# Tensor queue: the two-turn loop that selects "stream" and then "close" becomes direct branches between the same blocks

A Trainium2 kernel in Tile, reviewed for correctness before it was run.

## The reference

~~~python
import numpy as np
def setup_inputs():
    B, N = 8, 2176
    return {
        "a": np.random.randn(B, N, N).astype(np.float32),
        "b": np.random.randn(B, N, N).astype(np.float32),
    }
def reference(a, b):
    prod = np.matmul(a, b)
    traces = np.diagonal(prod, axis1=1, axis2=2).sum(axis=-1)
    return traces.astype(np.float32)
import numpy as _np_drawn
_drawn = setup_inputs
def setup_inputs():
    _np_drawn.random.seed(228853995)
    return _drawn()
~~~

## The kernel before

This version passed the check below.

~~~python
from contextlib import ExitStack
import concourse.bass as bass
import concourse.tile as tile
from concourse import mybir
from concourse.ordered_engine_set import OrderedEngineSet
from concourse._compat import with_exitstack
class Counted:
    def __init__(self, nc, name):
        self.sem, self.count = nc.alloc_semaphore(name), 0
    def by(self, ins, n=1):
        ins.then_inc(self.sem, n)
        self.count += n
        return self.count
@with_exitstack
def tile_matmul_trace_kernel(
    ctx: ExitStack,
    tc: tile.TileContext,
    a: bass.AP,
    b: bass.AP,
    out: bass.AP,
):
    nc = tc.nc
    P = 128
    BATCH, N, N2 = a.shape
    assert N == N2 and N % P == 0
    NT = N // P
    SIX, FIVE = 6, 5
    TWICE = 2 * SIX
    assert TWICE + FIVE == NT
    LAST = BATCH - 1
    FIRST = 2
    bf16 = mybir.dt.bfloat16
    f32 = mybir.dt.float32
    MUL, ADD = mybir.AluOpType.mult, mybir.AluOpType.add
    SLOTS = 3
    ON_TENSOR, TAKEN, CLOSE = 4, 3, 6
    SHARE = N - ON_TENSOR * P
    def sbuf(name, shape, dtype):
        return nc.alloc_sbuf_tensor(name, shape, dtype).ap()
    def psum(name, shape):
        return nc.alloc_psum_tensor(name, shape, f32).ap()
    at = sbuf("at", [P, NT, N], bf16)
    a_six = sbuf("a_six", [P, TWICE, N], bf16)
    rows_b = sbuf("rows_b", [P, NT, N], bf16)
    five, b_six = rows_b[:, 0:FIVE, :], rows_b[:, FIVE:, :]
    identity32 = sbuf("identity32", [P, P], f32)
    identity16 = sbuf("identity16", [P, P], bf16)
    ones = sbuf("ones", [P, 1], f32)
    sums = sbuf("sums", [P, TAKEN * BATCH], f32)
    late = sbuf("late", [P, 8], f32)
    ends = sbuf("ends", [P, 2], f32)
    diagonal = sbuf("diagonal", [P, P], bf16)
    result = sbuf("result", [P, BATCH], f32)
    slots = [psum(f"aT{k}", [P, 8, P]) for k in range(SLOTS)]
    trace_ps = psum("trace", [P, 4 * P])[:, 0:P]
    total = psum("total", [P, 4 * P])[0:1, 0:TAKEN * BATCH]
    groups = [(0, SIX, FIVE), (SIX * P, SIX, FIVE + SIX), (TWICE * P, FIVE, 0)]
    def tiles_of(rows, start, m):
        words = rows.bitcast(f32)
        dst = at[:, :, start:start + P * m].rearrange("q v (p r) -> q v p r", r=m)
        pairs, singles = [], []
        for first, bm, v in groups:
            if bm % 2 == 0:
                for t in range(bm // 2):
                    pairs.append((v + 2 * t, first // 2 + t, bm // 2))
            else:
                singles += [(v + r, first + r, bm) for r in range(bm)]
        for v, c0, step in pairs:
            yield (
                [(f32, r, words[:, r, c0:c0 + step * (P - 1) + 1:step]) for r in range(m)],
                dst[:, v:v + 2, :, :],
                lambda ps: ps[:, 0:m, :].bitcast(bf16).rearrange("q r (p s) -> q s p r", s=2),
            )
        each = 16 // m
        for at0 in range(0, len(singles), each):
            some = singles[at0:at0 + each]
            yield (
                [
                    (bf16, n * m + r, rows[:, r, c0:c0 + step * (P - 1) + 1:step])
                    for n, (_, c0, step) in enumerate(some) for r in range(m)
                ],
                dst[:, some[0][0]:some[0][0] + len(some), :, :],
                lambda ps, k=len(some): ps.bitcast(bf16).rearrange("q a b -> q (a b)")[
                    :, 0:k * m * P
                ].rearrange("q (n r p) -> q n p r", r=m, p=P),
            )
    six_tiles = [
        t for g in range(2)
        for t in tiles_of(a_six[:, g * SIX:(g + 1) * SIX, :], g * SIX * P, SIX)
    ]
    five_tiles = list(tiles_of(five, TWICE * P, FIVE))
    tiles = five_tiles + six_tiles
    EACH, HEAD = len(tiles), len(five_tiles)
    NECK = HEAD + len(six_tiles) // 2
    on_vector = [n for n in range(EACH) if n % 4 == 3]
    on_scalar = [n for n in range(EACH) if n not in on_vector]
    assert HEAD - 1 in on_vector and on_scalar[-1] == EACH - 1
    UPTO_HEAD = 1 + on_vector.index(HEAD - 1)
    def flat(t):
        return t.rearrange("p r k -> p (r k)")
    def six(src):
        return src[0:TWICE * P, :].rearrange("(g p r) k -> p g (r k)", g=2, r=SIX)
    def rows_of(src, start, m, r0, r1):
        return src[start:start + P * m, :].rearrange("(p r) k -> p (r k)", r=m)[:, r0 * N:r1 * N]
    by_twos = "p (g r) k -> p g (r k)"
    class Piece:
        def __init__(self, v0, v1, lo=0, hi=N):
            self.v0, self.v1, self.lo, self.hi = v0, v1, lo, hi
            start, m, base = next(g for g in groups if g[2] <= v0 < g[2] + g[1])
            r0, r1 = v0 - base, v1 - base
            assert r1 <= m and (v1 - v0 == 1 or (lo, hi) == (0, N))
            self.dst = flat(rows_b[:, v0:v1, :])[:, lo:hi + (v1 - v0 - 1) * N]
            src = b[LAST, start:start + P * m, :].rearrange("(p r) k -> p (r k)", r=m)
            self.src = src[:, r0 * N + lo:(r1 - 1) * N + hi]
    END = NT - 1
    pieces = [
        Piece(0, 5), Piece(5, 9), Piece(9, 11), Piece(11, 13), Piece(13, 14), Piece(14, 15),
        Piece(15, 16), Piece(END, NT, 6 * P, N), Piece(END, NT, 2 * P, 6 * P), Piece(END, NT, 0, 2 * P),
    ]
    whole = [piece for piece in pieces if piece.v1 < NT]
    long, middle, short = pieces[len(whole):]
    def counted(name):
        return Counted(nc, name)
    def semaphore(name):
        return nc.alloc_semaphore(name)
    d_a6, d_a5, d_b6, d_b5 = (counted(f"load_{x}") for x in ("a6", "a5", "b6", "b5"))
    d_a12, d_row = counted("load_a12"), counted("load_row")
    d_late = [counted(f"late{n}") for n in range(len(pieces))]
    zeros, ready, rounded = counted("zeros"), counted("ready"), counted("rounded")
    moved, clear = semaphore("moved"), semaphore("clear")
    for_scalar, for_vector = semaphore("for_scalar"), semaphore("for_vector")
    free = [semaphore(f"free{k}") for k in range(SLOTS)]
    uses = [len(range(k, EACH, SLOTS)) for k in range(SLOTS)]
    landed = semaphore("landed")
    scalar_done, vector_done = counted("scalar_done"), counted("vector_done")
    product, added = counted("product"), counted("added")
    parts, summed, resulted = counted("parts"), counted("summed"), counted("resulted")
    stored = counted("stored")
    gp, act, sp, dve, pe = nc.gpsimd, nc.scalar, nc.sync, nc.vector, nc.tensor
    words = flat(b_six[:, 0:2 * FIRST, :].bitcast(f32))
    def fetch(count, dst, src):
        count.by(gp.dma_start(out=dst, in_=src), 16)
    for r, issuer in enumerate((act, sp)):
        load = issuer.dma_start(
            out=words[:, r * N:(r + 1) * N], in_=rows_of(a[0], TWICE * P, FIVE, r, r + 1),
        )
        tc.no_tile_sem_insts.add(load.ins.name)
        d_row.by(load, 16)
    tc.close()
    tc.compile()
    fetch(d_a5, flat(five[:, FIRST:, :]), rows_of(a[0], TWICE * P, FIVE, FIRST, FIVE))
    fetch(d_a6, a_six.rearrange(by_twos, g=2), six(a[0]))
    for k in range(SLOTS):
        sp.sem_inc(free[k], 1 + uses[k])
    sp.sem_inc(clear)
    for n in range(BATCH):
        sp.wait_ge(d_a5.sem, 16 * (n + 1))
        if n == 0:
            sp.wait_ge(rounded.sem, 1)
        sp.sem_inc(moved)
        sp.wait_ge(d_a6.sem, 16 * (n + 1))
        sp.sem_inc(moved)
        if n == LAST:
            sp.wait_ge(d_a12.sem, 16)
        sp.sem_inc(moved)
    for k, piece in enumerate(whole):
        sp.wait_ge(d_late[k].sem, 16)
        sp.sem_inc(landed, piece.v1 - piece.v0)
    for n in range(BATCH):
        if n == 0:
            gp.wait_ge(zeros.sem, 2)
            for t in (identity32, identity16):
                ready.by(gp.affine_select(
                    out=t, in_=t, compare_op=mybir.AluOpType.not_equal, fill=1.0, base=0,
                    pattern=[[-1, P]], channel_multiplier=1,
                ))
        else:
            gp.wait_ge(product.sem, 2 * n - 1)
            fetch(d_a5, flat(five), rows_of(a[n], TWICE * P, FIVE, 0, FIVE))
            gp.wait_ge(scalar_done.sem, n)
            if n < LAST:
                fetch(d_a6, a_six.rearrange(by_twos, g=2), six(a[n]))
            else:
                for g, load in enumerate((d_a6, d_a12)):
                    fetch(
                        load, flat(a_six[:, g * SIX:(g + 1) * SIX, :]),
                        rows_of(a[n], g * SIX * P, SIX, 0, SIX),
                    )
        gp.wait_ge(for_vector, len(on_vector) * n + UPTO_HEAD)
        if n < LAST:
            fetch(d_b5, flat(five), rows_of(b[n], TWICE * P, FIVE, 0, FIVE))
            if n:
                gp.wait_ge(product.sem, 2 * n)
            fetch(d_b6, b_six.rearrange(by_twos, g=2), six(b[n]))
            continue
        for k, piece in enumerate(pieces):
            if k == 1:
                gp.wait_ge(product.sem, 2 * n)
            fetch(d_late[k], piece.dst, piece.src)
    act.wait_ge(d_row.sem, 16 * FIRST)
    rounded.by(act.copy(out=flat(five[:, 0:FIRST, :]), in_=words))
    with nc.Fori(0, BATCH, engines=OrderedEngineSet([act.engine])):
        act.wait_ge(clear, 1).then_inc(clear, -1)
        for k, t in enumerate(on_scalar):
            _, dst, view = tiles[t]
            act.wait_ge(for_scalar, 1 + k)
            ins = act.copy(out=dst, in_=view(slots[t % SLOTS]))
            ins.then_inc(free[t % SLOTS] if t != on_scalar[-1] else scalar_done.sem, 1)
        act.wait_ge(for_scalar, len(on_scalar)).then_inc(for_scalar, -len(on_scalar))
    ready.by(dve.memset(ones, 1.0))
    for t in (identity32, identity16):
        zeros.by(dve.memset(t, 0.0))
    zeros.by(dve.memset(diagonal, 0.0))
    dve.memset(sums, 0.0)
    def multiply_reduce(x, y, acc, out=None):
        return dve.tensor_tensor_reduce(
            out=x if out is None else out, in0=x, in1=y, scale=1.0, scalar=0.0,
            op0=MUL, op1=ADD, accum_out=acc,
        )
    once = nc.alloc_register(dve.engine, "once")
    dve.reg_mov(once, 1)
    with nc.Fori(
        0, dve.snap(once, min_val=1, max_val=BATCH), engines=OrderedEngineSet([dve.engine]),
        hint_back_edge=True,
    ):
        for n in range(BATCH):
            for k, t in enumerate(on_vector):
                _, dst, view = tiles[t]
                if k == 0 and n:
                    dve.wait_ge(product.sem, 2 * n).then_inc(clear, 1)
                dve.wait_ge(for_vector, len(on_vector) * n + k + 1)
                ins = dve.tensor_copy(out=dst, in_=view(slots[t % SLOTS]))
                if t != on_vector[-1]:
                    ins.then_inc(free[t % SLOTS], 1)
                else:
                    vector_done.by(ins)
            dve.wait_ge(vector_done.sem, n + 1).then_inc(free[on_vector[-1] % SLOTS], 1)
            dve.wait_ge(scalar_done.sem, n + 1).then_inc(free[on_scalar[-1] % SLOTS], 1)
            if n == LAST:
                continue
            for k, (load, t, v0) in enumerate(((d_b5, five, 0), (d_b6, b_six, FIVE))):
                dve.wait_ge(load.sem, 16 * (n + 1))
                product.by(multiply_reduce(
                    flat(at[:, v0:v0 + t.shape[1], :]), flat(t), sums[:, TAKEN * n + k:TAKEN * n + k + 1],
                ))
        taken = TAKEN * LAST
        for k, piece in enumerate(pieces):
            if piece is middle:
                continue
            if piece is whole[-1]:
                dve.wait_ge(parts.sem, k)
                parts.by(dve.reduce_sum(
                    out=sums[:, taken:taken + 1], in_=late[:, 0:k], axis=mybir.AxisListType.X,
                ))
            place = {whole[-1]: 1, long: 2}.get(piece)
            if piece is short:
                acc = ends[:, 0:1]
            else:
                acc = late[:, k:k + 1] if place is None else sums[:, taken + place:taken + place + 1]
            end = piece.hi if piece is short else N - CLOSE * P if piece is long else SHARE
            dve.wait_ge(d_late[k].sem, 16)
            x, y = (t[:, piece.v0:piece.v1, piece.lo:end] for t in (at, rows_b))
            parts.by(multiply_reduce(x, y, acc))
        dve.wait_ge(added.sem, 1)
        parts.by(multiply_reduce(identity32, trace_ps, ends[:, 1:2], out=diagonal))
        dve.wait_ge(summed.sem, 1)
        resulted.by(dve.reduce_sum(
            out=result[:1, :], in_=total.rearrange("o (b n) -> o b n", n=TAKEN),
            axis=mybir.AxisListType.X,
        ))
    alone = OrderedEngineSet([pe.engine])
    with nc.Fori(0, 2, engines=alone) as turn:
        fork = nc.cur_bb
        pe.br_eq(turn, 1, on_true="close", on_false="stream")
        with nc.body("close", valid_engines=alone):
            last = on_scalar[-1] % SLOTS
            pe.wait_ge(free[last], 1 + uses[last])
            pe.matmul(trace_ps, diagonal, diagonal, start=True, stop=False)
            x, y = flat(at), flat(rows_b)
            with nc.Fori(SHARE, SHARE + END * N, N, engines=alone) as first:
                pe.wait_ge(landed, 1).then_inc(landed, -1)
                for c in range(ON_TENSOR):
                    block = bass.ds(first + c * P, P)
                    pe.matmul(trace_ps, x[:, block], y[:, block], start=False, stop=False)
            for k, piece in enumerate(pieces):
                if piece in (long, middle):
                    pe.wait_ge(d_late[k].sem, 16)
                    for c in range(N - CLOSE * P if piece is long else piece.lo, piece.hi, P):
                        block = slice(END * N + c, END * N + c + P)
                        ins = pe.matmul(
                            trace_ps, x[:, block], y[:, block],
                            start=False, stop=piece is middle and c + P == piece.hi,
                        )
            added.by(ins)
            pe.br("meet")
        with nc.body("stream", valid_engines=alone):
            pe.wait_ge(ready.sem, 3)
            with nc.Fori(0, BATCH, engines=alone, hint_back_edge=True):
                for n, (moves, _, _) in enumerate(tiles):
                    use, k = divmod(n, SLOTS)
                    ps = slots[k]
                    if n == 0:
                        pe.wait_ge(moved, 1)
                    if use:
                        pe.wait_ge(free[k], 1 + use)
                    else:
                        pe.wait_ge(free[k], 1 + uses[k]).then_inc(free[k], -uses[k])
                    if n == HEAD:
                        pe.wait_ge(moved, 2)
                    elif n == NECK:
                        pe.wait_ge(moved, 3).then_inc(moved, -3)
                    for dtype, place, src in moves:
                        if dtype == f32:
                            last = pe.transpose(ps[:, place, :], src, identity32)
                        else:
                            ps16 = ps.bitcast(bf16).rearrange("q a b -> q (a b)")
                            last = pe.transpose(ps16[:, place * P:(place + 1) * P], src, identity16)
                    last.then_inc(for_vector if n in on_vector else for_scalar, 1)
            pe.br("meet")
        nc.switch_bb("meet", parent=fork)
    pe.wait_ge(parts.sem, len(whole) + 2)
    pe.matmul(total, ones, sums, start=True, stop=False)
    pe.wait_ge(parts.sem, len(whole) + 4)
    summed.by(pe.matmul(total[:, TAKEN * LAST:TAKEN * LAST + 2], ones, ends, start=False, stop=True))
    sp.wait_ge(resulted.sem, 1)
    stored.by(sp.dma_start(
        out=out.rearrange("(a b) -> a b", a=1), in_=result[:1, :],
    ), 16)
    sp.wait_ge(stored.sem, 16)
_INS = ['a', 'b']
_OUTS = [((8,), 'float32')]
def kernel(**inputs):
    import numpy as _np
    import concourse.bacc as _bacc
    import concourse.tile as _tile
    from concourse import mybir as _mybir
    from concourse.bass_utils import run_bass_kernel_spmd as _run
    nc = _bacc.Bacc("TRN2", target_bir_lowering=False, num_devices=1)
    arrays, args = {}, []
    for name in _INS:
        a = _np.ascontiguousarray(inputs[name])
        if a.dtype.kind in "iu":
            a = a.astype(_np.int64)
        arrays[f"in_{name}_dram"] = a
        args.append(nc.dram_tensor(f"in_{name}_dram", a.shape, _mybir.dt.from_np(a.dtype), kind="ExternalInput").ap())
    for i, (shape, dtype) in enumerate(_OUTS):
        dt = _mybir.dt.from_np(_np.dtype(dtype))
        args.append(nc.dram_tensor(f"out_{i}_dram", shape, dt, kind="ExternalOutput").ap())
    with _tile.TileContext(nc) as tc:
        tile_matmul_trace_kernel(tc, *args)
    r = _run(nc, [arrays], core_ids=[0])
    got = tuple(r.results[0][f"out_{i}_dram"] for i in range(len(_OUTS)))
    return got[0]
~~~

## The change

The Tensor engine streams transposes for all eight batches, then closes the last batch by accumulating diagonal blocks into `trace_ps`. The earlier version put both bodies in a two-turn loop and chose one with `br_eq`, which keeps "close" ahead of "stream" in the program text. This version removes the loop counter, the compare and the back edge. Tensor branches to "stream", "stream" branches to "close", and "close" branches to "meet", which takes a register test and a loop edge off the path into the last matmuls.

~~~diff
--- before.py
+++ after.py
@@ -268,57 +268,56 @@
             out=result[:1, :], in_=total.rearrange("o (b n) -> o b n", n=TAKEN),
             axis=mybir.AxisListType.X,
         ))
     alone = OrderedEngineSet([pe.engine])
-    with nc.Fori(0, 2, engines=alone) as turn:
-        fork = nc.cur_bb
-        pe.br_eq(turn, 1, on_true="close", on_false="stream")
-        with nc.body("close", valid_engines=alone):
-            last = on_scalar[-1] % SLOTS
-            pe.wait_ge(free[last], 1 + uses[last])
-            pe.matmul(trace_ps, diagonal, diagonal, start=True, stop=False)
-            x, y = flat(at), flat(rows_b)
-            with nc.Fori(SHARE, SHARE + END * N, N, engines=alone) as first:
-                pe.wait_ge(landed, 1).then_inc(landed, -1)
-                for c in range(ON_TENSOR):
-                    block = bass.ds(first + c * P, P)
-                    pe.matmul(trace_ps, x[:, block], y[:, block], start=False, stop=False)
-            for k, piece in enumerate(pieces):
-                if piece in (long, middle):
-                    pe.wait_ge(d_late[k].sem, 16)
-                    for c in range(N - CLOSE * P if piece is long else piece.lo, piece.hi, P):
-                        block = slice(END * N + c, END * N + c + P)
-                        ins = pe.matmul(
-                            trace_ps, x[:, block], y[:, block],
-                            start=False, stop=piece is middle and c + P == piece.hi,
-                        )
-            added.by(ins)
-            pe.br("meet")
-        with nc.body("stream", valid_engines=alone):
-            pe.wait_ge(ready.sem, 3)
-            with nc.Fori(0, BATCH, engines=alone, hint_back_edge=True):
-                for n, (moves, _, _) in enumerate(tiles):
-                    use, k = divmod(n, SLOTS)
-                    ps = slots[k]
-                    if n == 0:
-                        pe.wait_ge(moved, 1)
-                    if use:
-                        pe.wait_ge(free[k], 1 + use)
+    fork = nc.cur_bb
+    pe.br("stream")
+    with nc.body("close", valid_engines=alone):
+        last = on_scalar[-1] % SLOTS
+        pe.wait_ge(free[last], 1 + uses[last])
+        pe.matmul(trace_ps, diagonal, diagonal, start=True, stop=False)
+        x, y = flat(at), flat(rows_b)
+        with nc.Fori(SHARE, SHARE + END * N, N, engines=alone) as first:
+            pe.wait_ge(landed, 1).then_inc(landed, -1)
+            for c in range(ON_TENSOR):
+                block = bass.ds(first + c * P, P)
+                pe.matmul(trace_ps, x[:, block], y[:, block], start=False, stop=False)
+        for k, piece in enumerate(pieces):
+            if piece in (long, middle):
+                pe.wait_ge(d_late[k].sem, 16)
+                for c in range(N - CLOSE * P if piece is long else piece.lo, piece.hi, P):
+                    block = slice(END * N + c, END * N + c + P)
+                    ins = pe.matmul(
+                        trace_ps, x[:, block], y[:, block],
+                        start=False, stop=piece is middle and c + P == piece.hi,
+                    )
+        added.by(ins)
+        pe.br("meet")
+    with nc.body("stream", valid_engines=alone):
+        pe.wait_ge(ready.sem, 3)
+        with nc.Fori(0, BATCH, engines=alone, hint_back_edge=True):
+            for n, (moves, _, _) in enumerate(tiles):
+                use, k = divmod(n, SLOTS)
+                ps = slots[k]
+                if n == 0:
+                    pe.wait_ge(moved, 1)
+                if use:
+                    pe.wait_ge(free[k], 1 + use)
+                else:
+                    pe.wait_ge(free[k], 1 + uses[k]).then_inc(free[k], -uses[k])
+                if n == HEAD:
+                    pe.wait_ge(moved, 2)
+                elif n == NECK:
+                    pe.wait_ge(moved, 3).then_inc(moved, -3)
+                for dtype, place, src in moves:
+                    if dtype == f32:
+                        last = pe.transpose(ps[:, place, :], src, identity32)
                     else:
-                        pe.wait_ge(free[k], 1 + uses[k]).then_inc(free[k], -uses[k])
-                    if n == HEAD:
-                        pe.wait_ge(moved, 2)
-                    elif n == NECK:
-                        pe.wait_ge(moved, 3).then_inc(moved, -3)
-                    for dtype, place, src in moves:
-                        if dtype == f32:
-                            last = pe.transpose(ps[:, place, :], src, identity32)
-                        else:
-                            ps16 = ps.bitcast(bf16).rearrange("q a b -> q (a b)")
-                            last = pe.transpose(ps16[:, place * P:(place + 1) * P], src, identity16)
-                    last.then_inc(for_vector if n in on_vector else for_scalar, 1)
-            pe.br("meet")
-        nc.switch_bb("meet", parent=fork)
+                        ps16 = ps.bitcast(bf16).rearrange("q a b -> q (a b)")
+                        last = pe.transpose(ps16[:, place * P:(place + 1) * P], src, identity16)
+                last.then_inc(for_vector if n in on_vector else for_scalar, 1)
+        pe.br("close")
+    nc.switch_bb("meet", parent=fork)
     pe.wait_ge(parts.sem, len(whole) + 2)
     pe.matmul(total, ones, sums, start=True, stop=False)
     pe.wait_ge(parts.sem, len(whole) + 4)
     summed.by(pe.matmul(total[:, TAKEN * LAST:TAKEN * LAST + 2], ones, ends, start=False, stop=True))
~~~

## The check

The check is the build for the chip, then a run in the instruction-level simulator with its race detector on. The run must end, and the outputs must be finite and agree with the reference within bounds. The ways it can end:

A. it passes
B. a data race: two accesses to the same memory (SBUF, PSUM or DRAM) that nothing orders
C. a semaphore race: a wait that different increments can meet, or an increment or clear that is not ordered with a wait and can change what the wait sees
D. deadlock or hang: instructions wait on each other for ever, whether the build finds the cycle, the simulator stops, or the run times out
E. NaN or inf turns up in an output or on the way
F. wrong values: finite, but they differ from the reference by more than the check allows
G. a read of memory that was never written or still holds another tile's data, or an access out of bounds
H. the build refuses the kernel: no space, an operand or instruction that the hardware rules do not allow, or a check of the builder such as low-precision accumulation
I. the chip stops the program with an error

## The review, before the run

Only Tensor's control flow changes. No operand, buffer, semaphore or other queue is edited.

**Path.** Old order: turn 0 ran "stream", turn 1 ran "close", then the tail. New order: `pe.br("stream")`, eight trips, `pe.br("close")`, close, `pe.br("meet")`, tail. Each body still runs once, in the same order. "close" lies earlier in the text, so `pe.br("close")` jumps backwards. It closes no cycle, because "close" leaves for "meet".

**Builder.** This is the place that deserves the least trust. `fork` was a Tensor-only loop body. It is now the block after the Vector loop, which all queues share, and only Tensor gets a branch there. SP must reach `sp.wait_ge(resulted.sem, 1)` in "meet" by falling past blocks marked `valid_engines=alone`. In the passing version SP already passed the same Tensor-only blocks without a branch of its own. `nc.switch_bb("meet", parent=fork)` should now take its engines from a block where all are valid, which the SP store needs. String targets ahead of their block were already used by `pe.br("meet")`, and "close" was already a target by name. A builder that refuses a backward branch outside a loop is the remaining risk.

**Registers.** `first` is set up and used only in "close", and the trip counter only in "stream". Textual order already differed from execution order before. The `turn` register has no remaining use.

**`free`.** There are 8 five-row tiles and 18 six-row tiles, so `EACH` is 26 and slot uses are 9, 9 and 8. The last scalar tile is 25, on slot 1. SP seeds slot 1 with 10. The trip's first use waits for 10 and subtracts 9. Nine evacuations then bring it back to 10, the ninth through `dve.wait_ge(scalar_done.sem, n + 1).then_inc(free[on_scalar[-1] % SLOTS], 1)`. "close" waits for `1 + uses[last]`, which is 10. The subtraction of trip 8 precedes it on Tensor, so an old 10 cannot satisfy it.

**`moved`, `landed`.** SP raises `moved` by 3 per batch and the stream subtracts 3 at `NECK`. `landed` receives 5+4+2+2+1+1+1 = 16, and the inner loop takes `END` = 16 trips of one each. Neither count depended on the outer loop.

**`at`.** Scalar and Vector write it. Vector waits for `vector_done` and `scalar_done` before the slot credit that "close" waits on, so all of the last batch's writes are ordered before the matmuls.

**`rows_b`.** The inner loop is held by `landed`, and the long and middle pieces by `d_late[k].sem`. Vector writes its products over columns below the Tensor share: up to 13·128 for whole pieces, up to 11·128 for the long piece, and 0 to 256 for the short one. Tensor's blocks are disjoint from these.

**`diagonal`.** Vector zeroes it before it enters its loop, and "close" is reached only after Vector's later credits. Vector writes it again only after `added.sem`, which is raised by the last matmul.

**PSUM.** Three slots of two banks, plus `trace` and `total` of one each, make eight banks. The opening zero matmul starts the `trace_ps` group and the middle piece stops it. The Trainium skill's PSUM page says a starting matmul clears the accumulate bits of its own bank only, and `total` has another bank. An earlier entry into "close" cannot disturb a slot.

**End counts.** `parts` receives 7 pieces, 1 reduction, long, short and the trace: 11. Tensor waits for 9 and then 11. The 9 needs no `added`; the 11 needs `added`, which "close" has already issued.

**Numerics.** Same operations, same accumulation order, same dtypes.

Entering "close" sooner changes time only, since every input there sits behind a wait.

Chances: A 0.75, B 0.02, C 0.02, D 0.07, E 0.01, F 0.02, G 0.01, H 0.09, I 0.01.

Forecast: A.

## The result

The version passed the check. It also gave the right result on a Trainium2 chip.

## An earlier try

An earlier version of this change failed with a semaphore race:

~~~text
SemaphoreRace: SP (I-135) waits for semaphore $124 free1 >= 10 but is not ordered after PE (I-531) (decremented it to 1), which can make it false again: on hardware the wait may pass before that, after it, or never.
~~~

From that version to this one:

~~~diff
--- before.py
+++ after.py
@@ -163,8 +163,6 @@
         if n == LAST:
             sp.wait_ge(d_a12.sem, 16)
         sp.sem_inc(moved)
-    last = on_scalar[-1] % SLOTS
-    sp.wait_ge(free[last], 1 + uses[last])
     for k, piece in enumerate(whole):
         sp.wait_ge(d_late[k].sem, 16)
         sp.sem_inc(landed, piece.v1 - piece.v0)
@@ -212,7 +210,7 @@
     ready.by(dve.memset(ones, 1.0))
     for t in (identity32, identity16):
         zeros.by(dve.memset(t, 0.0))
-    zeros.by(dve.memset(trace_ps, 0.0))
+    zeros.by(dve.memset(diagonal, 0.0))
     dve.memset(sums, 0.0)
     def multiply_reduce(x, y, acc, out=None):
         return dve.tensor_tensor_reduce(
@@ -274,6 +272,9 @@
     fork = nc.cur_bb
     pe.br("stream")
     with nc.body("close", valid_engines=alone):
+        last = on_scalar[-1] % SLOTS
+        pe.wait_ge(free[last], 1 + uses[last])
+        pe.matmul(trace_ps, diagonal, diagonal, start=True, stop=False)
         x, y = flat(at), flat(rows_b)
         with nc.Fori(SHARE, SHARE + END * N, N, engines=alone) as first:
             pe.wait_ge(landed, 1).then_inc(landed, -1)
~~~

## Why

**Semaphore `free1`.** This is the place the earlier try decides. Slot 1 serves tiles 1, 4, …, 25 of the 26, so `uses` is 9 and SP seeds it with 10. On every trip Tensor's tile 1 waits for 10 and subtracts 9 (`then_inc(free[k], -uses[k])`). Nine evacuations then raise it from 1 to 10. The value 10 therefore stands after the seed and again after each trip, and means "the last batch is evacuated" only to a queue known to be past the eighth subtraction.

In the passing version that wait, `pe.wait_ge(free[last], 1 + uses[last])`, stands on Tensor, in "close". The subtractions are on the same queue, and `pe.br("close")` follows all eight trips. An old 10 cannot satisfy it.

The earlier try had the same branches but put this wait on SP, before its `d_late` waits. The tool refused it: "not ordered after PE (I-531) (decremented it to 1)". Counting shows which trip is open. SP had passed `d_a12`, whose load GpSimd issues after `product` reaches 13. Vector raises that product only after it has returned the credits of the seventh trip. So SP is past seven subtractions and nothing orders it after the eighth. It could pass on the seventh trip's 10 and raise `landed`. `landed` would then show that rows of `b` had arrived but not that `at` was complete: Scalar and Vector might still be writing it. That consequence is read from the code, not run.

By the same count, an SP wait placed after the first `d_late` wait would follow the eighth subtraction. That load is issued after `for_vector` reaches 6·7 + 2 = 44, a signal from tile 7 of the last trip. Not run.

**The seed of `trace_ps`.** The earlier try cleared it with a Vector memset; the passing version starts the group with `pe.matmul(trace_ps, diagonal, diagonal, start=True, stop=False)` on a zeroed `diagonal`. Nobody waits for the third count of `zeros`, and `ready` does not cover that memset. The `free` wait just above the matmul does: the credit that brings it to 10 comes from Vector after its own wait on `vector_done`, which is raised by a `tensor_copy` later in Vector's queue than the memset. The tool text says nothing against the old seed, and the Trainium skill's PSUM page counts a zero memset with no starting matmul as sound on trn2.

**Reads of `at` in "close".** Vector returns the last credit after `vector_done` and `scalar_done` reach 8, so all copies are done. Vector's later products write `at` in columns 0 to 13·128 of a whole row group. Tensor reads the four blocks above. In the last row Tensor takes 11·128 to 17·128 and 2·128 to 6·128, and Vector the rest.

**Branches.** Each block runs once, in the order stream, close, meet. The pass shows that the builder takes a backward `pe.br("close")` outside a loop, and that SP still reaches its store in "meet".

**Not settled.** The last step from the earlier try moved the wait and changed the seed together; either alone is not run. The tool stopped at one race, so a second in that version is not excluded. No timing is shown, so what the removed loop saved is unknown.

## On a chip

The version gave the right result on a Trainium2 chip, which supports the backward branch and the order of the blocks there. One right result does not cover every timing of the queues; for that the argument rests on the waits in the code and on the race detector. What it costs or saves in time is shown nowhere.

## The review in hindsight

The forecast was right. The step that decided it: "The subtraction of trip 8 precedes it on Tensor, so an old 10 cannot satisfy it." That is the order the earlier try lacked, when the same wait stood on SP.

The review gave its least trust to the builder and put only 0.02 on a semaphore race. It closed that suspicion by naming the queue, so the low figure had a ground.

There is one real flaw. Under `rows_b` it says "Vector writes its products over columns below the Tensor share". `multiply_reduce` writes `out=x if out is None else out`, and `x` comes from `at`. So `rows_b` is only read there, and the columns listed belong to the safety of `at`. The ranges are right and the conclusion stands, but the paragraph on `at` should have carried the argument, because it treats only Scalar's and Vector's evacuation copies as writers.

## What to carry to other kernels

When a semaphore is lowered and refilled on each trip, its full value recurs, and a wait that takes that value to mean the last refill is sound only on a queue ordered after the last lowering. When a wait moves to another queue, or control flow around it is rebuilt, count which trip's lowering the waiting queue is known to have passed. If the wait is on the queue that lowers the semaphore, check that it comes after the last lowering in the order the queue executes, which here is not the order of the program text.
